# A change to a kernel

A Trainium2 kernel in raw Bass. Each change is traced through the code before it is run; then its result is given, and at the end why.

## The inputs

From the reference program:

~~~python
D_MODEL = 1024
BATCH = 1
SEQ = 256
DEPTH = 2
HEAD_DIM = 64
N_HEADS_SB = 8
N_HEADS_RET = 8
N_HEADS_SWA = 16
N_KV_SWA = 4
WINDOW = 128
Q_BLOCK = 128
RET_CHUNK = 128
ROPE_THETA = 10000.0
N_GROUPS = 4
EXPERTS_PER_GROUP = 8
N_EXPERTS = N_GROUPS * EXPERTS_PER_GROUP
TOP_K_IN_GROUP = 2
D_EXPERT = 512
MOE_BLOCK = 256
EPS = 1e-6
W_SB = N_HEADS_SB * HEAD_DIM
W_RET = N_HEADS_RET * HEAD_DIM
IN_AB = 3 * W_SB + 4 * W_RET
OUT_AB = W_SB + W_RET
W_Q_SWA = N_HEADS_SWA * HEAD_DIM
W_KV_SWA = N_KV_SWA * HEAD_DIM
IN_C = W_Q_SWA + 2 * W_KV_SWA
N_EVEN = (DEPTH + 1) // 2
N_ODD = DEPTH // 2
kernel_name = 'hybrid_sb_retnet_swa_hmoe'
_drawn_inputs = setup_inputs
def setup_inputs(seed: int = 0) -> dict:
    key = jax.random.key(seed)
    ks = jax.random.split(key, 20)
    f32 = jnp.float32
    nrm = lambda k, shape, fan_in: jax.random.normal(k, shape, f32) * (fan_in ** -0.5)
    return {
        'x': jax.random.normal(ks[0], (BATCH, SEQ, D_MODEL), f32),
        'attn_norm_g': 1.0 + 0.02 * jax.random.normal(ks[1], (DEPTH, D_MODEL), f32),
        'ffn_norm_g': 1.0 + 0.02 * jax.random.normal(ks[2], (DEPTH, D_MODEL), f32),
        'w_in_ab': nrm(ks[3], (N_EVEN, D_MODEL, IN_AB), D_MODEL),
        'w_out_ab': nrm(ks[4], (N_EVEN, OUT_AB, D_MODEL), OUT_AB),
        'ret_gn_g': 1.0 + 0.02 * jax.random.normal(ks[5], (N_EVEN, W_RET), f32),
        'w_in_c': nrm(ks[6], (N_ODD, D_MODEL, IN_C), D_MODEL),
        'b_in_c': 0.02 * jax.random.normal(ks[7], (N_ODD, IN_C), f32),
        'sinks': 0.5 * jax.random.normal(ks[8], (N_ODD, N_HEADS_SWA), f32),
        'w_out_c': nrm(ks[9], (N_ODD, W_Q_SWA, D_MODEL), W_Q_SWA),
        'b_out_c': 0.02 * jax.random.normal(ks[10], (N_ODD, D_MODEL), f32),
        'w_group': nrm(ks[11], (DEPTH, D_MODEL, N_GROUPS), D_MODEL),
        'w_expert_router': nrm(ks[12], (DEPTH, D_MODEL, N_EXPERTS), D_MODEL),
        'w_gate': nrm(ks[13], (DEPTH, N_EXPERTS, D_MODEL, D_EXPERT), D_MODEL),
        'w_up': nrm(ks[14], (DEPTH, N_EXPERTS, D_MODEL, D_EXPERT), D_MODEL),
        'w_down': nrm(ks[15], (DEPTH, N_EXPERTS, D_EXPERT, D_MODEL), D_EXPERT),
        'final_norm_g': 1.0 + 0.02 * jax.random.normal(ks[16], (D_MODEL,), f32),
    }
def setup_inputs(seed=0):
    import zlib
    import numpy as np
    out = dict(_drawn_inputs(seed))
    spreads = {}
    factors = {'sinks': 4.896, 'final_norm_g': 2.864}
    for name, (base, spread) in spreads.items():
        noise = np.random.default_rng([zlib.crc32(name.encode()), seed]).standard_normal(out[name].shape)
        drawn = base * np.exp(spread * noise) if base else spread * noise
        out[name] = __import__('jax').numpy.asarray(drawn.astype(out[name].dtype))
    for name, factor in factors.items():
        out[name] = (out[name] * factor).astype(out[name].dtype)
    return out
~~~

## The kernel

This version passes the check below. Parts that the changes do not touch are left out, as marked.

~~~python
from contextlib import ExitStack
import numpy as np
import concourse.bass as bass
from concourse import mybir
F32 = mybir.dt.float32
I32 = mybir.dt.int32
ALU = mybir.AluOpType
ACT = mybir.ActivationFunctionType
AX_X = mybir.AxisListType.X
P = 128
D = 1024
S = 256
NB = S // P
KD = D // P
HD = 64
HALF = 512
DEPTH = 2
SB_HEADS = 8
SB_GROUPS = SB_HEADS // 2
RET_HEADS = 8
TRI = 384
AB_IN = 7
AB_UNITS = AB_IN + 2
SWA_HEADS = 16
KV_HEADS = 4
C_IN = 3
C_UNITS = C_IN + 2
EXPERTS = 32
# ... lines 29 to 32 left out
CAP = 64
# ... lines 34 to 43 left out
def tables(attn_norm_g, ffn_norm_g, ret_gn_g, w_group, w_expert_router):
    f32 = np.float32
    p, c = np.arange(P)[:, None], np.arange(P)[None, :]
    before = (p < c).astype(f32)
# ... lines 48 to 51 left out
    sin2 = np.concatenate([-sin, sin], 1).reshape(NB, P, HD).transpose(1, 0, 2).reshape(P, -1)
    gains = np.stack([attn_norm_g, ffn_norm_g], 1).reshape(2 * DEPTH, P, KD).transpose(1, 0, 2).reshape(P, -1)
    early = np.concatenate([gains, np.eye(P, dtype=f32), before, before - 1, cos2, sin2], 1)
# ... lines 55 to 60 stand in the diff
    router = np.concatenate([w_group, w_expert_router], 2).reshape(DEPTH, P, KD, ROUTER)
    router = router.transpose(1, 0, 2, 3).reshape(P, -1)
    gn_gain = ret_gn_g[0].reshape(4, P).T
    late = np.concatenate([router, gn_gain, swa, np.tile(row, (P, 1))], 1)
    return early.astype(f32), late.astype(f32), decay.reshape(P, -1).astype(f32)
def hybrid_trunk(nc, x, w_in_ab, w_out_ab, w_in_c, b_in_c, sinks, w_out_c, b_out_c, w_gate, w_up, w_down,
                 final_norm_g, early_table, late_table, decay_table, out):
    ctx = ExitStack()
    with ctx:
# ... lines 70 to 77 left out
        hnT = sb("hnT", [P, KD, S])
# ... lines 79 to 93 left out
        def carve(*shape, at=None):
            n = int(np.prod(shape))
            lo = pos[0] if at is None else at
            if at is None:
                pos[0] += n
            assert lo + n <= 16800
            v = arena[:, lo:lo + n]
            if len(shape) == 2:
                v = v.rearrange("p (a b) -> p a b", a=shape[0])
            if len(shape) == 3:
                v = v.rearrange("p (a b c) -> p a b c", a=shape[0], b=shape[1])
            return v
        sb_qT, sb_kT, sb_v = carve(SB_GROUPS, S), carve(SB_GROUPS, S), carve(NB, HALF)
        sb_w = carve(4, TRI)
        r_q, r_k, r_v, r_gate = (carve(NB, HALF) for _ in range(4))
# ... lines 109 to 118 stand in the diff
        c_kT = carve(KV_HEADS, S)
        c_s, c_p, c_pT = carve(2, TRI), carve(2, TRI), carve(2, TRI)
        c_o = carve(NB, D)
        c_min, c_sum, c_den = (carve(SWA_HEADS, NB) for _ in range(3))
        c_bin, c_bout = carve(C_IN * HALF), carve(D)
        c_qT = hnT
        attT = carve(KD, S, at=0)
        pos[0] = 0
        pick, pick_w = carve(NB, P), carve(NB, P)
        xeT = carve(KD, P)
        e_silu, e_h, e_hT = carve(DE), carve(DE), carve(MH, P)
        e_y = carve(D)
        pick_wT = carve(S)
        final_gain = carve(D, at=15700)
        spent = [0]
        def small(*shape):
            n = int(np.prod(shape))
            v = tmp[:, spent[0]:spent[0] + n]
            spent[0] += n
            if len(shape) == 2:
# ... lines 139 to 154 left out
        for table, parts in ((early, EARLY), (late, LATE)):
            lo = 0
# ... lines 157 to 160 left out
        ident, before, neg_from = spot["ident"], spot["before"], spot["neg_from"]
# ... lines 162 to 166 left out
        bank = [ctx.enter_context(nc.psum_tensor(f"bank{i}", [P, HALF], F32)) for i in range(8)]
# ... lines 168 to 176 left out
        normed = sem("normed")
        h_done = sem("h_done")
        out_ready = sem("out_ready")
# ... lines 180 to 191 stand in the diff
        for l in range(DEPTH):
            m = {n: sem(f"m{l}_{n}") for n in (
                "logits", "group_less", "group_exp", "second", "second_exp", "chosen", "ranked", "fullest",
# ... lines 195 to 200 left out
        w_ab_v = w_in_ab[0].rearrange("(p k) n -> p k n", k=KD)
        w_c_v = w_in_c[0].rearrange("(p k) n -> p k n", k=KD)
        wo_ab_v = w_out_ab[0].rearrange("(u c p) n -> u p c n", u=2, p=P)
# ... lines 204 to 209 stand in the diff
            return ring[:, s, :].rearrange("p (c n) -> p c n", c=4)
        def c_slot(u):
            return (AB_UNITS + u) % RING
        def moe_slot(l, j):
            return (AB_UNITS + l * C_UNITS + j) % RING
        def flat(v):
            return v.rearrange("p a b -> p (a b)")
# ... lines 217 to 230 left out
        def of_block(t, b):
            return t[:, b * P:(b + 1) * P]
# ... lines 233 to 237 left out
        def head_rows(t, head, chunk=None):
            off = (head % 2) * HD
            return t[off:off + HD, head // 2 if chunk is None else chunk, :]
# ... lines 241 to 294 left out
        def _(pool):
            steps = [0]
# ... lines 297 to 312 left out
                pool.tensor_tensor(flat(dst), flat(rope_a), flat(rope_b), ALU.add).then_inc(ab["roped"], 1)
# ... lines 314 to 332 left out
            for u in range(C_IN):
                heads = SB_HEADS if u else KV_HEADS
# ... lines 335 to 350 left out
        def _(act):
            steps = [0]
# ... lines 353 to 367 left out
            act.dma_start(flat(decay), decay_table).then_inc(decay_in, 16)
            def evac(u, dst, func, scale):
                act.wait_ge(ab["used"], u + 1)
                for j in range(2):
                    op = act.activation(dst[j], bank[2 * (u % 2) + j][:], func, scale=scale)
                op.then_inc(ab["act_evac"], 1)
            def chunks(t):
                return [flat(t[:, 2 * j:2 * j + 2, :]) for j in range(2)]
            def blocks(t):
                return [t[:, b, :] for b in range(NB)]
# ... lines 378 to 396 left out
            log1p(2)
            evac(5, blocks(r_v), ACT.Copy, 1.0)
# ... lines 399 to 409 stand in the diff
                act.activation(g_exp, g_less, ACT.Exp).then_inc(m["group_exp"], 1)
                act.wait_ge(m["second"], 1)
                act.activation(e_ratio, e_max2, ACT.Exp).then_inc(m["second_exp"], 1)
                def silu(i, first=False):
                    act.wait_ge(m["used"], 3 * i + 1)
                    if not first:
                        act.wait_ge(m["hidden"], i)
                    act.activation(e_silu, bank[6][:], ACT.Silu).then_inc(m["silu"], 1)
                def copy_hidden(i):
                    act.wait_ge(m["h_turned"], i + 1)
                    act.activation(flat(e_hT), bank[6][:], ACT.Copy).then_inc(m["hT"], 1)
                def copy_last(i):
                    act.wait_ge(m["used"], 3 * i)
                    act.activation(e_y[:, HALF:D], bank[5][:], ACT.Copy).then_inc(m["y_high"], 1)
                    act.wait_ge(m["pickT"], i)
                    act.activation(pick_wT, bank[7][:, 0:S], ACT.Copy).then_inc(m["pickT_sb"], 1)
# ... lines 426 to 435 left out
            act.dma_start(sinks_b[:], row_bcast(sinks, SWA_HEADS)).then_inc(bias_in, 16)
            act.dma_start(c_bin, row_bcast(b_in_c, C_IN * HALF)).then_inc(bias_in, 16)
            act.dma_start(c_bout, row_bcast(b_out_c, D)).then_inc(bias_in, 16)
            act.dma_start(final_gain, row_bcast(final_norm_g, D)).then_inc(bias_in, 16)
            experts(0)
            mean_squares(2)
            def turn_in(done, n, dst, banks, scale, signal):
                act.wait_ge(done, n)
                for j in range(2):
                    op = act.activation(flat(dst[:, 2 * j:2 * j + 2, :]), bank[banks[j]][:], ACT.Copy, scale=scale)
                op.then_inc(signal, 1)
            def prob(t):
                act.wait_ge(cc["masked"], t + 1)
                if t >= 2:
                    act.wait_ge(cc["p_turned"], t - 1)
# ... lines 451 to 453 left out
                op.then_inc(cc["prob"], 1)
                if t % 4 == 3:
                    act.wait_ge(cc["sink"], t // 4 + 1)
                    act.activation(c_den[:, t - 3:t + 1, :], c_den[:, t - 3:t + 1, :],
# ... lines 458 to 471 stand in the diff
        @block.tensor
        def _(pe):
            def turn(dst, src):
                return pe.transpose(dst, src, ident)
            def turn_normed(n):
                if n == 0:
                    pe.wait_ge(early_in, 16)
                for b in range(NB):
                    pe.wait_ge(rms_done, NB * n + b + 1)
                    for k in range(KD):
                        op = turn(of_block(bank[4 + 2 * b + k // 4], k % 4), hr[:, b, k, :])
# ... lines 483 to 493 stand in the diff
                s = u % RING
# ... lines 495 to 502 stand in the diff
                else:
                    for c in range(4):
                        for k in range(KD):
                            op = pe.matmul(dst[c // 2][:, (c % 2) * S:(c % 2 + 1) * S],
# ... lines 507 to 525 stand in the diff
                    pe.wait_ge(ones_set, 2)
                for s in range(2):
                    dst, t = bank[4 + 2 * (g % 2) + s], sb_w[:, 2 * (g % 2) + s, :]
                    for cols, src, m in (((0, S), (0, S), neg_from), ((P, S), (S, TRI), neg_ones[:]),
                                         ((S, TRI), (S, TRI), neg_from)):
                        op = pe.matmul(dst[:, cols[0]:cols[1]], m, t[:, src[0]:src[1]], start=False, stop=True,
                                       skip_group_check=True)
                op.then_inc(ab["cum"], 1)
            def stick_values(g):
# ... lines 535 to 549 stand in the diff
            in_proj(2)
            stick_scores(0)
            in_proj(3)
# ... lines 553 to 557 left out
            stick_scores(2)
            in_proj(5)
# ... lines 560 to 614 stand in the diff
                    op = turn(of_block(bank[2 + b], c), r_c[:, b, c * P:(c + 1) * P])
# ... lines 616 to 626 stand in the diff
                for b in range(NB):
                    for k in range(KD):
                        op = pe.matmul(bank[0][:, b * CAP:b * CAP + ROUTER], hnT[:, k, b * P:(b + 1) * P],
# ... lines 630 to 644 left out
                def both(i, kind, dst, lhsT, steps, cols):
                    for s in range(2):
                        pe.wait_ge(m["landed"][2 * kind + s], 16 * (i + 1))
                    unit = [(slot_out if kind == 2 else slot_in)(moe_slot(l, 2 * kind + s)) for s in range(2)]
                    for q in range(steps):
                        for s in range(2):
                            rows = slice(s * CAP, (s + 1) * CAP)
# ... lines 652 to 660 left out
                def combine(i, first=False, last=False):
# ... lines 662 to 664 left out
                    for b in range(NB):
                        for half in range(2):
                            op = pe.matmul(bank[2 * b + half][:], pick_wT[:, b * P:(b + 1) * P],
                                           e_y[:, half * HALF:(half + 1) * HALF], start=first, stop=last,
                                           skip_group_check=True)
                    if last:
                        op.then_inc(m["combined"], 1)
                def pair(i, first=False, second=False, final=False):
# ... lines 673 to 680 left out
                    both(i, 1, bank[7], xeT, KD, slice(0, DE)).then_inc(m["used"], 1)
# ... lines 682 to 696 left out
                    both(i, 2, bank[5], e_hT, MH, slice(HALF, D)).then_inc(m["used"], 1)
# ... lines 698 to 707 left out
                pair(last, final=True)
                turn_weights(n)
                combine(n, last=True)
# ... lines 711 to 727 stand in the diff
                    for b in range(NB):
                        lo = (c % 2) * S + b * P
# ... lines 730 to 795 stand in the diff
        def _(dve):
            steps = [0]
            def link(op):
                steps[0] += 1
                op.then_inc(dve_step, 1)
                dve.wait_ge(dve_step, steps[0])
            def norm(n):
                for b in range(NB):
                    dve.wait_ge(rooted, NB * n + b + 1)
                    if n < 2 * DEPTH:
                        dve.tensor_scalar(hr[:, b].rearrange("p k c -> p c k"),
                                          h[:, b, :].rearrange("p (c k) -> p c k", k=KD), rstd[:, n, b:b + 1], None,
                                          ALU.mult).then_inc(rms_done, 1)
                    else:
                        dve.scalar_tensor_tensor(out=flat(hr[:, b]), in0=h[:, b, :], scalar=rstd[:, n, b:b + 1],
                                                 in1=final_gain, op0=ALU.mult, op1=ALU.mult).then_inc(out_ready, 1)
            def spread_normed(n):
                dve.wait_ge(early_in, 16)
                for b in range(NB):
                    for q in range(2):
                        dve.wait_ge(turned, 4 * n + 2 * b + q + 1)
                        dve.tensor_tensor(hnT[:, 4 * q:4 * q + 4, b * P:(b + 1) * P],
                                          bank[4 + 2 * b + q][:].rearrange("p (k c) -> p k c", k=4),
                                          spread(gains[:, n, 4 * q:4 * q + 4], P), ALU.mult).then_inc(normed, 1)
# ... lines 820 to 834 left out
            def concat(g):
# ... lines 836 to 838 left out
                op.then_inc(ab["cat"], 1)
            def rotate(v):
                dve.wait_ge(ab["used"], 4 + v)
                if v:
                    dve.wait_ge(ab["roped"], v)
                for b in range(NB):
                    src = bank[2 * ((3 + v) % 2) + b][:]
# ... lines 846 to 848 left out
                op.then_inc(ab["rope_mul"], 1)
# ... lines 850 to 862 left out
            dve.wait_ge(ab["rq_turned"], 1)
            for j in range(2):
                op = dve.tensor_copy(flat(r_qT[:, 2 * j:2 * j + 2, :]), bank[2 + j][:])
            op.then_inc(ab["rq"], 1)
# ... lines 867 to 880 stand in the diff
            dve.tensor_reduce(gn_sum[:, 0], by_head[0], AX_X, ALU.add)
            link(dve.tensor_reduce(gn_sum[:, 1], by_head[1], AX_X, ALU.add))
# ... lines 883 to 891 left out
            dve.wait_ge(ab["act_evac"], 5)
            dve.tensor_tensor(flat(r_c), flat(r_c), flat(r_gate), ALU.mult).then_inc(ab["gn"], 1)
# ... lines 894 to 898 left out
            def residual(b, banks):
                for half in range(2):
                    cols = slice(half * HALF, (half + 1) * HALF)
                    op = dve.tensor_tensor(h[:, b, cols], h[:, b, cols], bank[banks[2 * b + half]][:], ALU.add)
                op.then_inc(h_done, 1)
            dve.wait_ge(ab["out"], 1)
            residual(0, OUT_BANKS)
            dve.wait_ge(ab["used"], AB_UNITS)
            residual(1, OUT_BANKS)
            def experts(l):
# ... lines 909 to 951 left out
                rows = rank.rearrange("p b g e -> p b (g e)")
# ... lines 953 to 955 left out
                for j in range(PASSES):
                    cols = slice(j * EXPERTS, (j + 1) * EXPERTS)
# ... lines 958 to 1011 left out
            experts(0)
            norm(2)
            spread_normed(2)
            dve.wait_ge(bias_in, 64)
            link(dve.tensor_scalar(sink_neg[:], sinks_b[:], -1.0, None, ALU.mult))
            for u in range(C_IN):
                heads = SB_HEADS if u else KV_HEADS
                w = heads * HD
                dve.wait_ge(cc["used"], u + 1)
                for b in range(NB):
                    op = dve.tensor_tensor(c_in[:, b, :], bank[2 * (u % 2) + b][:], c_bin[:, C_COLS[u]:C_COLS[u] + HALF],
                                           ALU.add)
                op.then_inc(cc["biased"], 1)
                dve.wait_ge(cc["biased"], u + 1)
                if u == 0:
                    dve.tensor_copy(c_v, c_in[:, :, w:2 * w])
                for b in range(NB):
                    op = dve.tensor_tensor(per_head(c_a[:, b, 0:w], heads), per_head(c_in[:, b, 0:w], heads),
                                           over_heads(cos[:, b, :], heads), ALU.mult)
                link(op)
                dve.wait_ge(cc["rope_swap"], u + 1)
                if u:
                    op = dve.tensor_tensor(c_q[:, :, (u - 1) * HALF:u * HALF], c_a, c_b, ALU.add)
                else:
                    for copy in range(2):
                        for b in range(NB):
                            op = dve.tensor_tensor(
                                c_k[:, b].rearrange("p (h a c) -> p h a c", h=KV_HEADS, a=2)[:, :, copy, :],
                                c_a[:, b, 0:w].rearrange("p (h c) -> p h c", c=HD),
                                c_b[:, b, 0:w].rearrange("p (h c) -> p h c", c=HD), ALU.add)
                op.then_inc(cc["roped"], 1)
            def masked(t):
                dve.wait_ge(cc["scores"], t + 1)
                if t >= 2:
                    dve.wait_ge(cc["prob"], t - 1)
                for b, cols in enumerate((slice(0, P), slice(P, TRI))):
                    op = dve.tensor_tensor_reduce(out=c_s[:, t % 2, cols], in0=bank[4 + t % 2][:, cols],
                                                  in1=swa_mask[:, cols], scale=1.0, scalar=sink_neg[:, t:t + 1],
                                                  op0=ALU.add, op1=ALU.min, accum_out=c_min[:, t, b:b + 1])
                op.then_inc(cc["masked"], 1)
                if t % 4 == 3:
                    dve.wait_ge(cc["masked"], t + 1)
                    dve.tensor_tensor(c_den[:, t - 3:t + 1, :], c_min[:, t - 3:t + 1, :],
                                      spread(sink_neg[:, t - 3:t + 1], NB), ALU.subtract).then_inc(cc["sink"], 1)
            def copy_p(t):
                dve.wait_ge(cc["p_turned"], t + 1)
                if t >= 2:
                    dve.wait_ge(cc["o"], t - 1)
                dve.tensor_copy(c_pT[:, t % 2, :], bank[6 + t % 2][:, 0:TRI]).then_inc(cc["pT"], 1)
            def normalise(g):
                hs = slice(4 * g, 4 * g + 4)
                dve.wait_ge(cc["prob"], 4 * g + 4)
                dve.wait_ge(cc["sink_exp"], g + 1)
                link(dve.tensor_tensor(c_den[:, hs, :], c_den[:, hs, :], c_sum[:, hs, :], ALU.add))
                link(dve.reciprocal(c_den[:, hs, :], c_den[:, hs, :]))
                dve.wait_ge(cc["o"], 4 * g + 4)
                for b in range(NB):
                    op = dve.tensor_tensor(c_o[:, b, g * S:(g + 1) * S].rearrange("p (h e) -> p h e", e=HD),
# ... lines 1070 to 1092 stand in the diff
            norm(4)
_INS = ["x", "w_in_ab", "w_out_ab", "w_in_c", "b_in_c", "sinks", "w_out_c", "b_out_c", "w_gate", "w_up",
        "w_down", "final_norm_g"]
# ... lines 1096 to 1107 left out
~~~

## The check

Each version is built for the chip and then run in the instruction-level simulator with its race detector on. The run must end, and the outputs must be finite and agree with the reference within bounds. A version can fail by a data race, a semaphore race, a deadlock, NaN or inf, wrong values, a read of memory that it has not written, or a refusal by the build. The simulator fills memory that was never written with NaN and refuses most reads of bytes that still belong to an earlier tile.

## Change 1, to the kernel above

~~~diff
--- before.py
+++ after.py
@@ -55,6 +55,7 @@
     log_g = np.log(f32(1.0) - f32(2.0) ** (f32(-5.0) - np.arange(RET_HEADS, dtype=f32)))
     ahead = np.arange(S, dtype=f32)[None, None, :] - np.arange(P, dtype=f32)[:, None, None]
     decay = np.where(ahead >= 0, np.exp(log_g[None, :, None] * np.maximum(ahead, 0)), 0) * HD ** -0.5
+    decay = np.concatenate([decay, decay[:, :, 0:P]], 2)
     diag = np.where(c <= p, 0, BIG)
     swa = np.concatenate([diag, np.where(c > p, 0, BIG), diag], 1)
     row = np.concatenate([np.arange(CAP), np.arange(GROUPS, 0, -1), np.arange(PER_GROUP, 0, -1)])
@@ -109,10 +110,11 @@
         rope_a, rope_b = carve(NB, HALF), carve(NB, HALF)
         r_w = carve(2, TRI)
         catT = carve(KD, S)
-        decay = carve(RET_HEADS, S)
+        decay = carve(RET_HEADS, TRI)
         r_qT = hnT[:, 0:4, :]
         r_kT = hnT[:, 4:8, :]
         r_c, r_sq = rope_a, rope_b
+        r_oT = r_sq.rearrange("p b c -> p (b c)").rearrange("p (c n) -> p c n", c=4)
         pos[0] = 0
         c_q, c_k, c_v = carve(NB, D), carve(NB, KV_HEADS * 2 * HD), carve(NB, KV_HEADS * HD)
         c_in, c_a, c_b = carve(NB, HALF), carve(NB, HALF), carve(NB, HALF)
@@ -180,12 +182,13 @@
         out_done = sem("out_done")
         ab = {n: sem("ab_" + n) for n in (
             "used", "act_evac", "rope_mul", "roped", "z", "log1p", "softplus", "cum", "expw",
-            "weights", "av", "cat", "rq_turned", "rk_turned", "rq", "rk", "inner", "decayed", "ret_o",
+            "weights", "av", "cat", "rq_turned", "rk_turned", "rq", "rk", "inner", "decayed", "ret_o", "oT", "ret_turned",
             "gn", "gn_var", "gn_root", "gn_turned", "gn_cat", "out")}
         ab_landed = [sem(f"ab_landed{i}") for i in range(RING)]
         cc = {n: sem("c_" + n) for n in (
             "used", "biased", "rope_swap", "roped", "k_turned", "k", "q_turned", "q", "scores", "masked",
-            "prob", "sink", "sink_exp", "p_turned", "pT", "o", "o_norm", "o_turned", "att_act", "att_dve",
+            "prob", "sink", "sink_exp", "p_turned", "pT", "o", "o_norm", "low_turned", "att_low", "high_turned",
+            "att_high_act", "att_high_dve",
             "out", "bias_h")}
         c_landed = [sem(f"c_landed{i}") for i in range(C_UNITS)]
         moe = []
@@ -204,6 +207,7 @@
         wo_c_v = w_out_c[0].rearrange("(u c p) n -> u p c n", u=2, p=P)
         C_COLS = [2 * HALF, 0, HALF]
         OUT_BANKS = [0, 1, 6, 7]
+        C_OUT_BANKS = [2, 3, 6, 7]
         def slot_in(s):
             return ring[:, s, :].rearrange("p (k n) -> p k n", k=KD)
         def slot_out(s):
@@ -399,11 +403,14 @@
             stick_weights(2)
             log1p(3)
             stick_weights(3)
-            evac(6, blocks(r_gate), ACT.Silu, 1.0)
             act.wait_ge(ab["rk_turned"], 1)
             for j in range(2):
-                op = act.activation(flat(r_kT[:, 2 * j:2 * j + 2, :]), bank[4 + j][:], ACT.Copy)
+                op = act.activation(flat(r_kT[:, 2 * j:2 * j + 2, :]), bank[2 + j][:], ACT.Copy)
             op.then_inc(ab["rk"], 1)
+            evac(6, blocks(r_gate), ACT.Silu, 1.0)
+            for j in range(2):
+                act.wait_ge(ab["ret_o"], 2 * j + 2)
+                act.activation(flat(r_oT[:, 2 * j:2 * j + 2, :]), bank[4 + j][:], ACT.Copy).then_inc(ab["oT"], 1)
             def experts(l):
                 m = moe[l]
                 act.wait_ge(m["group_less"], 1)
@@ -458,14 +465,20 @@
                                    ACT.Exp).then_inc(cc["sink_exp"], 1)
             turn_in(cc["k_turned"], 1, c_kT, (6, 7), 1.0, cc["k"])
             turn_in(cc["q_turned"], 1, c_qT[:, 0:4, :], (4, 5), -(HD ** -0.5), cc["q"])
+            def low(b):
+                act.wait_ge(cc["low_turned"], b + 1)
+                act.activation(attT[:, 0:4, b * P:(b + 1) * P], bank[1][:].rearrange("p (c n) -> p c n", c=4),
+                               ACT.Copy).then_inc(cc["att_low"], 1)
             for t in range(SWA_HEADS):
-                if t == 6:
+                if t == 8:
                     turn_in(cc["q_turned"], 2, c_qT[:, 4:8, :], (2, 3), -(HD ** -0.5), cc["q"])
+                if t == 14:
+                    low(0)
                 prob(t)
-            for b in range(NB):
-                act.wait_ge(cc["o_turned"], 2 * b + 2)
-                act.activation(attT[:, 4:8, b * P:(b + 1) * P], bank[3 + 2 * b][:].rearrange("p (c n) -> p c n", c=4),
-                               ACT.Copy).then_inc(cc["att_act"], 1)
+            low(1)
+            act.wait_ge(cc["high_turned"], 1)
+            act.activation(attT[:, 4:8, 0:P], bank[4][:].rearrange("p (c n) -> p c n", c=4),
+                           ACT.Copy).then_inc(cc["att_high_act"], 1)
             mean_squares(3)
             experts(1)
             mean_squares(4)
@@ -483,11 +496,11 @@
                         if k % 4 == 3:
                             op.then_inc(turned, 1)
                 pe.wait_ge(normed, 4 * (n + 1))
-            def project(dst, unit):
-                for b in range(NB):
-                    for k in range(KD):
-                        op = pe.matmul(dst[b][:], hnT[:, k, b * P:(b + 1) * P], unit[:, k, :],
-                                       start=(k == 0), stop=(k == KD - 1))
+            def project(dst, unit, steps=range(NB * KD)):
+                for step in steps:
+                    b, k = divmod(step, KD)
+                    op = pe.matmul(dst[b][:], hnT[:, k, b * P:(b + 1) * P], unit[:, k, :],
+                                   start=(k == 0), stop=(k == KD - 1))
                 return op
             turn_normed(0)
             def in_proj(u):
@@ -495,8 +508,8 @@
                 pe.wait_ge(ab_landed[s], 16 * (u // RING + 1))
                 if u in (2, 3, 4):
                     pe.wait_ge(ab["act_evac"], u - 1)
-                if u in (5, 6):
-                    pe.wait_ge(ab["rope_mul"], u - 4)
+                if u == 5:
+                    pe.wait_ge(ab["rope_mul"], 1)
                 dst = bank[2 * (u % 2):2 * (u % 2) + 2]
                 if u >= 2:
                     op = project(dst, slot_in(s))
@@ -507,19 +520,19 @@
                                            slot_in(s)[:, k, c * P:(c + 1) * P], hnT[:, k, :],
                                            start=(k == 0), stop=(k == KD - 1))
                 op.then_inc(ab["used"], 1)
-            def triangle(dst, kT, qT):
-                pe.matmul(dst[:, 0:S], kT[:, 0:P], qT, start=True, stop=True, skip_group_check=True)
-                return pe.matmul(dst[:, S:TRI], kT[:, P:S], qT[:, P:S], start=False, stop=True,
-                                 skip_group_check=True)
+            def triangles(dst, kT, qT, pair):
+                heads = [(dst[s], head_rows(kT, 2 * pair + s), head_rows(qT, 2 * pair + s)) for s in range(2)]
+                for d, k, q in heads:
+                    pe.matmul(d[:, 0:S], k[:, 0:P], q, start=True, stop=True, skip_group_check=True)
+                for d, k, q in heads:
+                    op = pe.matmul(d[:, S:TRI], k[:, P:S], q[:, P:S], start=False, stop=True, skip_group_check=True)
+                return op
             def stick_scores(g):
                 if g == 0:
                     pe.wait_ge(ab["act_evac"], 2)
                 if g >= 2:
                     pe.wait_ge(ab["cat"], g - 1)
-                for s in range(2):
-                    head = 2 * g + s
-                    op = triangle(bank[4 + 2 * (g % 2) + s], head_rows(sb_kT, head), head_rows(sb_qT, head))
-                op.then_inc(ab["z"], 1)
+                triangles(bank[4 + 2 * (g % 2):6 + 2 * (g % 2)], sb_kT, sb_qT, g).then_inc(ab["z"], 1)
             def stick_sums(g):
                 pe.wait_ge(ab["softplus"], 2 * g + 2)
                 if g == 0:
@@ -535,15 +548,12 @@
                 pe.wait_ge(ab["weights"], 2 * g + 2)
                 if g == 0:
                     pe.wait_ge(ab["act_evac"], 3)
-                for s in range(2):
-                    head = 2 * g + s
-                    t = sb_w[:, 2 * (g % 2) + s, :]
-                    rows = slice(s * HD, (s + 1) * HD)
-                    v = [sb_v[:, b, head * HD:(head + 1) * HD] for b in range(NB)]
-                    lo, hi = (bank[4 + 2 * (g % 2) + b][rows, TRI:HALF] for b in range(NB))
-                    pe.matmul(lo, v[0], t[:, 0:P], start=True, stop=True)
-                    pe.matmul(hi, v[0], t[:, P:S], start=True, stop=False)
-                    op = pe.matmul(hi, v[1], t[:, S:TRI], start=False, stop=True)
+                for b, cols, to in ((0, slice(0, P), 0), (0, slice(P, S), 1), (1, slice(S, TRI), 1)):
+                    for s in range(2):
+                        head = 2 * g + s
+                        op = pe.matmul(bank[4 + 2 * (g % 2) + to][s * HD:(s + 1) * HD, TRI:HALF],
+                                       sb_v[:, b, head * HD:(head + 1) * HD], sb_w[:, 2 * (g % 2) + s, cols],
+                                       start=(b == 0), stop=(b == to))
                 op.then_inc(ab["av"], 1)
             in_proj(0)
             in_proj(1)
@@ -560,55 +570,64 @@
             stick_values(1)
             stick_sums(2)
             stick_scores(3)
-            in_proj(6)
+            def turn_r(src):
+                for c in range(4):
+                    for b in range(NB):
+                        lo = (c % 2) * S + b * P
+                        op = turn(bank[2 + c // 2][:, lo:lo + P], src[:, b, c * P:(c + 1) * P])
+                return op
+            pe.wait_ge(ab_landed[0], 32)
+            pe.wait_ge(ab["rope_mul"], 2)
+            project(bank[0:2], slot_in(0), range(0, 10))
+            pe.wait_ge(ab["act_evac"], 4)
+            pe.wait_ge(ab["roped"], 2)
+            turn_r(r_q).then_inc(ab["rq_turned"], 1)
             stick_values(2)
             stick_sums(3)
-            pe.wait_ge(ab["act_evac"], 4)
-            pe.wait_ge(ab["roped"], 2)
-            for c in range(4):
-                for b in range(NB):
-                    op = turn(bank[2 + c // 2][:, (c % 2) * S + b * P:(c % 2) * S + (b + 1) * P],
-                              r_q[:, b, c * P:(c + 1) * P])
-            op.then_inc(ab["rq_turned"], 1)
-            pe.wait_ge(ab["cat"], 3)
-            for c in range(4):
-                for b in range(NB):
-                    op = turn(bank[4 + c // 2][:, (c % 2) * S + b * P:(c % 2) * S + (b + 1) * P],
-                              r_k[:, b, c * P:(c + 1) * P])
-            op.then_inc(ab["rk_turned"], 1)
+            project(bank[0:2], slot_in(0), range(10, 16)).then_inc(ab["used"], 1)
+            pe.wait_ge(ab["rq"], 1)
+            turn_r(r_k).then_inc(ab["rk_turned"], 1)
             stick_values(3)
-            def inner(head):
-                if head == 0:
-                    pe.wait_ge(ab["rq"], 1)
+            def inner(pair):
+                if pair == 0:
                     pe.wait_ge(ab["rk"], 1)
-                if head >= 2:
-                    pe.wait_ge(ab["decayed"], head - 1)
-                triangle(bank[2 + head % 2], head_rows(r_kT, head),
-                         head_rows(r_qT, head)).then_inc(ab["inner"], 1)
-            def ret_values(head):
-                pe.wait_ge(ab["decayed"], head + 1)
-                t = r_w[:, head % 2, :]
-                cols = slice(head * HD, (head + 1) * HD)
-                pe.matmul(bank[4][:, cols], t[:, 0:P], r_v[:, 0, cols], start=True, stop=True)
-                pe.matmul(bank[5][:, cols], t[:, P:S], r_v[:, 0, cols], start=True, stop=False)
-                pe.matmul(bank[5][:, cols], t[:, S:TRI], r_v[:, 1, cols], start=False,
-                          stop=True).then_inc(ab["ret_o"], 1)
+                else:
+                    pe.wait_ge(ab["decayed"], 2 * pair)
+                triangles(bank[2:4], r_kT, r_qT, pair).then_inc(ab["inner"], 1)
+            def ret_values(pair):
+                pe.wait_ge(ab["decayed"], 2 * pair + 2)
+                if pair == 0:
+                    pe.wait_ge(ab["cat"], 3)
+                for b, frm, to in ((0, slice(0, S), slice(0, S)), (1, slice(S, TRI), slice(P, S))):
+                    for s in range(2):
+                        head = 2 * pair + s
+                        dst = bank[4 + pair // 2][s * HD:(s + 1) * HD, (pair % 2) * S:(pair % 2 + 1) * S]
+                        op = pe.matmul(dst[:, to], r_v[:, b, head * HD:(head + 1) * HD], r_w[:, s, frm],
+                                       start=(b == 0), stop=(b == 1), skip_group_check=True)
+                op.then_inc(ab["ret_o"], 1)
+            def out_proj(t, banks, b, unit, part, steps=range(8)):
+                for step in steps:
+                    half, c = step // 4, 4 * part + step % 4
+                    op = pe.matmul(bank[banks[2 * b + half]][:], t[:, c, b * P:(b + 1) * P],
+                                   unit[:, c % 4, half * HALF:(half + 1) * HALF], start=(c == 0), stop=(c == KD - 1))
+                return op
             inner(0)
-            for head in range(1, RET_HEADS):
-                inner(head)
-                ret_values(head - 1)
-            ret_values(RET_HEADS - 1)
-            def out_proj(t, c, b, half, unit):
-                return pe.matmul(bank[OUT_BANKS[2 * b + half]][:], t[:, c, b * P:(b + 1) * P],
-                                 unit[:, c % 4, half * HALF:(half + 1) * HALF], start=(c == 0), stop=(c == KD - 1))
             pe.wait_ge(ab_landed[1], 32)
             pe.wait_ge(ab["act_evac"], 5)
-            pe.wait_ge(ab["cat"], 4)
+            for pair in range(4):
+                if pair < 3:
+                    inner(pair + 1)
+                ret_values(pair)
+                if pair == 0:
+                    pe.wait_ge(ab["cat"], 4)
+                out_proj(catT, OUT_BANKS, 0, slot_out(1), 0, range(pair, pair + 1))
+            pe.wait_ge(ab["oT"], 2)
             for b in range(NB):
-                for half in range(2):
-                    for c in range(4):
-                        op = out_proj(catT, c, b, half, slot_out(1))
-            op.then_inc(ab["used"], 1)
+                for c in range(4):
+                    op = turn(of_block(bank[2 + b], c), r_oT[:, c, b * P:(b + 1) * P])
+            op.then_inc(ab["ret_turned"], 1)
+            out_proj(catT, OUT_BANKS, 0, slot_out(1), 0, range(4, 8))
+            out_proj(catT, OUT_BANKS, 1, slot_out(1), 0).then_inc(ab["used"], 1)
             pe.wait_ge(ab["gn"], 1)
             for b in range(NB):
                 for c in range(4):
@@ -616,11 +635,8 @@
             op.then_inc(ab["gn_turned"], 1)
             pe.wait_ge(ab_landed[2], 32)
             pe.wait_ge(ab["gn_cat"], 1)
-            for b in range(NB):
-                for half in range(2):
-                    for c in range(4, 8):
-                        op = out_proj(catT, c, b, half, slot_out(2))
-                op.then_inc(ab["out"] if b == 0 else ab["used"], 1)
+            out_proj(catT, OUT_BANKS, 0, slot_out(2), 1).then_inc(ab["out"], 1)
+            out_proj(catT, OUT_BANKS, 1, slot_out(2), 1).then_inc(ab["used"], 1)
             def experts(l):
                 m = moe[l]
                 pe.wait_ge(late_in, 16)
@@ -711,17 +727,16 @@
             turn_normed(1)
             experts(0)
             turn_normed(2)
-            for u in range(C_IN):
+            for u in range(2):
                 pe.wait_ge(c_landed[u], 16)
-                if u == 2:
-                    pe.wait_ge(cc["biased"], 1)
-                project(bank[2 * (u % 2):2 * (u % 2) + 2], slot_in(c_slot(u))).then_inc(cc["used"], 1)
-            pe.wait_ge(cc["roped"], 1)
-            for c in range(4):
-                for b in range(NB):
-                    op = turn(bank[6 + c // 2][:, (c % 2) * S + b * P:(c % 2) * S + (b + 1) * P],
-                              c_k[:, b, c * P:(c + 1) * P])
-            op.then_inc(cc["k_turned"], 1)
+                project(bank[2 * u:2 * u + 2], slot_in(c_slot(u))).then_inc(cc["used"], 1)
+                if u == 0:
+                    pe.wait_ge(cc["roped"], 1)
+                    for c in range(4):
+                        for b in range(NB):
+                            op = turn(bank[6 + c // 2][:, (c % 2) * S + b * P:(c % 2) * S + (b + 1) * P],
+                                      c_k[:, b, c * P:(c + 1) * P])
+                    op.then_inc(cc["k_turned"], 1)
             def turn_q(j, banks):
                 pe.wait_ge(cc["roped"], j + 2)
                 for c in range(4):
@@ -730,66 +745,104 @@
                         op = turn(bank[banks[c // 2]][:, lo:lo + P],
                                   c_q[:, b, j * HALF + c * P:j * HALF + (c + 1) * P])
                 op.then_inc(cc["q_turned"], 1)
-            turn_q(0, (4, 5))
-            def swa_scores(t):
-                if t < 2:
+            def high_q(lo, hi):
+                return project(bank[0:2], slot_in(c_slot(2)), range(lo, hi))
+            def swa_scores(pair):
+                if pair == 0:
                     pe.wait_ge(cc["k"], 1)
                     pe.wait_ge(cc["q"], 1)
                 else:
-                    pe.wait_ge(cc["masked"], t - 1)
-                if t == SWA_HEADS // 2:
+                    pe.wait_ge(cc["masked"], 2 * pair)
+                if pair == SWA_HEADS // 4:
                     pe.wait_ge(cc["q"], 2)
-                qT, kT = head_rows(c_qT, t), head_rows(c_kT, t, t // 4)
-                dst = bank[4 + t % 2]
-                pe.matmul(dst[:, 0:P], qT[:, 0:P], kT[:, 0:P], start=True, stop=True)
-                pe.matmul(dst[:, P:TRI], qT[:, P:S], kT, start=True, stop=True).then_inc(cc["scores"], 1)
-            def turn_p(t):
-                pe.wait_ge(cc["prob"], t + 1)
-                if t >= 2:
-                    pe.wait_ge(cc["pT"], t - 1)
-                for j in range(3):
-                    op = turn(of_block(bank[6 + t % 2], j), c_p[:, t % 2, j * P:(j + 1) * P])
-                op.then_inc(cc["p_turned"], 1)
-            def swa_values(t):
-                g = t // 4
-                pe.wait_ge(cc["pT"], t + 1)
-                if t == 0:
+                heads = [(bank[4 + s], head_rows(c_qT, 2 * pair + s), head_rows(c_kT, s, pair // 2)) for s in range(2)]
+                for dst, qT, kT in heads:
+                    pe.matmul(dst[:, 0:P], qT[:, 0:P], kT[:, 0:P], start=True, stop=True)
+                for dst, qT, kT in heads:
+                    pe.matmul(dst[:, P:TRI], qT[:, P:S], kT, start=True, stop=True).then_inc(cc["scores"], 1)
+            def turn_p(pair):
+                for t in (2 * pair, 2 * pair + 1):
+                    pe.wait_ge(cc["prob"], t + 1)
+                    if t >= 2:
+                        pe.wait_ge(cc["pT"], t - 1)
+                    for j in range(3):
+                        op = turn(of_block(bank[6 + t % 2], j), c_p[:, t % 2, j * P:(j + 1) * P])
+                    op.then_inc(cc["p_turned"], 1)
+            def swa_values(pair):
+                g = pair // 2
+                if pair == 0:
                     pe.wait_ge(cc["biased"], 3)
-                if t % 4 == 0 and g >= 2:
-                    pe.wait_ge(cc["o_norm"], g - 1)
-                pT, dst, cols = c_pT[:, t % 2, :], bank[g % 2], slice(g * HD, (g + 1) * HD)
-                lo, hi = (dst[:, b * S + (t % 4) * HD:b * S + (t % 4 + 1) * HD] for b in range(NB))
-                pe.matmul(lo, pT[:, 0:P], c_v[:, 0, cols], start=True, stop=True)
-                pe.matmul(hi, pT[:, P:S], c_v[:, 0, cols], start=True, stop=False)
-                pe.matmul(hi, pT[:, S:TRI], c_v[:, 1, cols], start=False, stop=True).then_inc(cc["o"], 1)
-            for t in range(SWA_HEADS + 3):
-                if t < SWA_HEADS:
-                    swa_scores(t)
-                if 2 <= t < SWA_HEADS + 2:
-                    turn_p(t - 2)
-                if t >= 3:
-                    swa_values(t - 3)
-                if t == 3:
-                    turn_q(1, (2, 3))
+                if pair == 4:
+                    pe.wait_ge(cc["o_norm"], 1)
+                if pair == 6:
+                    pe.wait_ge(cc["att_low"], 2)
+                for t in (2 * pair, 2 * pair + 1):
+                    pe.wait_ge(cc["pT"], t + 1)
+                    pT, dst, cols = c_pT[:, t % 2, :], bank[g % 2], slice(g * HD, (g + 1) * HD)
+                    lo, hi = (dst[:, b * S + (t % 4) * HD:b * S + (t % 4 + 1) * HD] for b in range(NB))
+                    pe.matmul(lo, pT[:, 0:P], c_v[:, 0, cols], start=True, stop=True)
+                    pe.matmul(hi, pT[:, P:S], c_v[:, 0, cols], start=True, stop=False)
+                    pe.matmul(hi, pT[:, S:TRI], c_v[:, 1, cols], start=False, stop=True).then_inc(cc["o"], 1)
+            def turn_low(b):
+                if b == 0:
+                    pe.wait_ge(cc["o_norm"], 2)
+                else:
+                    pe.wait_ge(cc["att_low"], 1)
+                for c in range(4):
+                    op = turn(of_block(bank[1], c), c_o[:, b, c * P:(c + 1) * P])
+                op.then_inc(cc["low_turned"], 1)
+            def out_low(lo, hi):
+                return out_proj(attT, C_OUT_BANKS, 0, slot_out(c_slot(3)), 0, range(lo, hi))
+            pe.wait_ge(c_landed[2], 16)
+            pe.wait_ge(cc["biased"], 1)
+            high_q(0, 7)
+            turn_q(0, (4, 5))
+            high_q(7, 9)
+            swa_scores(0)
+            high_q(9, 12)
+            swa_scores(1)
+            turn_p(0)
+            high_q(12, 16).then_inc(cc["used"], 1)
+            swa_scores(2)
+            turn_p(1)
+            swa_values(0)
+            swa_scores(3)
+            turn_p(2)
+            swa_values(1)
+            turn_q(1, (2, 3))
+            swa_scores(4)
+            turn_p(3)
+            swa_values(2)
+            swa_scores(5)
+            turn_p(4)
+            swa_values(3)
+            swa_scores(6)
+            turn_p(5)
+            swa_values(4)
+            swa_scores(7)
+            turn_p(6)
+            turn_low(0)
+            swa_values(5)
+            pe.wait_ge(c_landed[3], 16)
+            pe.wait_ge(cc["att_low"], 1)
+            out_low(0, 2)
+            turn_low(1)
+            turn_p(7)
+            out_low(2, 5)
+            swa_values(6)
+            out_low(5, 8)
+            swa_values(7)
+            out_proj(attT, C_OUT_BANKS, 1, slot_out(c_slot(3)), 0).then_inc(cc["used"], 1)
             pe.wait_ge(cc["o_norm"], 4)
             for b in range(NB):
-                for c in range(KD):
-                    op = turn(of_block(bank[2 + 2 * b + c // 4], c % 4), c_o[:, b, c * P:(c + 1) * P])
-                    if c % 4 == 3:
-                        op.then_inc(cc["o_turned"], 1)
-            for part in range(2):
-                pe.wait_ge(c_landed[C_IN + part], 16)
-                if part == 0:
-                    pe.wait_ge(cc["att_dve"], 2)
-                else:
-                    pe.wait_ge(cc["att_act"], 2)
-                for b in range(NB):
-                    for half in range(2):
-                        for c in range(4 * part, 4 * part + 4):
-                            op = out_proj(attT, c, b, half, slot_out(c_slot(C_IN + part)))
-                    if part and b == 0:
-                        op.then_inc(cc["out"], 1)
-                op.then_inc(cc["used"], 1)
+                for c in range(4):
+                    op = turn(of_block(bank[4 + b], c), c_o[:, b, (4 + c) * P:(5 + c) * P])
+                op.then_inc(cc["high_turned"], 1)
+            pe.wait_ge(c_landed[4], 16)
+            pe.wait_ge(cc["att_high_act"], 1)
+            out_proj(attT, C_OUT_BANKS, 0, slot_out(c_slot(4)), 1).then_inc(cc["out"], 1)
+            pe.wait_ge(cc["att_high_dve"], 1)
+            out_proj(attT, C_OUT_BANKS, 1, slot_out(c_slot(4)), 1).then_inc(cc["used"], 1)
             turn_normed(3)
             experts(1)
         @block.vector
@@ -867,14 +920,13 @@
             concat(3)
             dve.wait_ge(decay_in, 16)
             for head in range(RET_HEADS):
-                dve.wait_ge(ab["inner"], head + 1)
+                dve.wait_ge(ab["inner"], head // 2 + 1)
                 if head >= 2:
-                    dve.wait_ge(ab["ret_o"], head - 1)
-                dve.tensor_tensor(r_w[:, head % 2, 0:S], bank[2 + head % 2][:, 0:S], decay[:, head, :], ALU.mult)
-                dve.tensor_tensor(r_w[:, head % 2, S:TRI], bank[2 + head % 2][:, S:TRI], decay[:, head, 0:P],
+                    dve.wait_ge(ab["ret_o"], head // 2)
+                dve.tensor_tensor(r_w[:, head % 2, :], bank[2 + head % 2][:, 0:TRI], decay[:, head, :],
                                   ALU.mult).then_inc(ab["decayed"], 1)
-            dve.wait_ge(ab["ret_o"], RET_HEADS)
-            by_head = [bank[4 + b][:].rearrange("p (h e) -> p h e", e=HD) for b in range(NB)]
+            dve.wait_ge(ab["ret_turned"], 1)
+            by_head = [bank[2 + b][:].rearrange("p (h e) -> p h e", e=HD) for b in range(NB)]
             heads_of = [t.rearrange("p b (h e) -> p (b h) e", e=HD) for t in (r_c, r_sq)]
             sums = gn_sum.rearrange("p b h -> p (b h)")
             rs = gn_rstd.rearrange("p b h -> p (b h)")
@@ -1070,23 +1122,23 @@
                                            bank[g % 2][:, b * S:(b + 1) * S].rearrange("p (h e) -> p h e", e=HD),
                                            spread(c_den[:, hs, b], HD), ALU.mult)
                 op.then_inc(cc["o_norm"], 1)
-            for t in range(SWA_HEADS + 3):
-                if t < SWA_HEADS:
-                    masked(t)
-                if 2 <= t < SWA_HEADS + 2:
-                    copy_p(t - 2)
-                if t >= 7 and t % 4 == 3:
-                    normalise((t - 7) // 4)
+            for pair in range(SWA_HEADS // 2 + 1):
+                if pair < SWA_HEADS // 2:
+                    masked(2 * pair)
+                    masked(2 * pair + 1)
+                if pair > 0:
+                    copy_p(2 * pair - 2)
+                    copy_p(2 * pair - 1)
+                if pair >= 4 and pair % 2 == 0:
+                    normalise(pair // 2 - 2)
             normalise(3)
-            for b in range(NB):
-                dve.wait_ge(cc["o_turned"], 2 * b + 1)
-                dve.tensor_copy(attT[:, 0:4, b * P:(b + 1) * P],
-                                bank[2 + 2 * b][:].rearrange("p (c n) -> p c n", c=4)).then_inc(cc["att_dve"], 1)
+            dve.wait_ge(cc["high_turned"], 2)
+            dve.tensor_copy(attT[:, 4:8, P:S], bank[5][:].rearrange("p (c n) -> p c n", c=4)).then_inc(cc["att_high_dve"], 1)
             dve.wait_ge(cc["bias_h"], 1)
             dve.wait_ge(cc["out"], 1)
-            residual(0, OUT_BANKS)
+            residual(0, C_OUT_BANKS)
             dve.wait_ge(cc["used"], C_UNITS)
-            residual(1, OUT_BANKS)
+            residual(1, C_OUT_BANKS)
             norm(3)
             spread_normed(3)
             experts(1)
~~~

### Trace

1. Hunks in order.
   - `tables`: `decay` widened to 384 columns per head.
   - carves: `decay = carve(RET_HEADS, TRI)`; `r_oT` is a view of `r_sq`.
   - semaphores: `oT`, `ret_turned`, `low_turned`, `att_low`, `high_turned`, `att_high_act`, `att_high_dve`; new `C_OUT_BANKS`.
   - scalar: the `r_kT` copy reads banks 2,3 and precedes `evac(6)`; `oT` copies from banks 4,5; `low(b)`; `turn_in` for the second q half at t == 8.
   - tensor, layer 0: `project` takes `steps`; `triangles` interleaves head pairs; `stick_values` reordered; unit 6 split into steps 0-9 and 10-15; retention output transposed in banks 4,5, then turned to banks 2,3; `out_proj` with banks.
   - tensor, layer 1: k turn after unit 0; unit 2 split by `high_q`; paired scores and values; early low half of the output.
   - vector: one decay multiply per head; `by_head` on banks 2,3; paired loop; residual banks.

2. Space. Elements: 3 × 1024 + 1536 + 4096 + 2048 + 768 + 2048 = 13568 before `decay`; plus 8 × 384 = 3072 gives 16640. The assert bound is 16800, so 160 elements (640 bytes) remain. The carve fits.

3. Does `final_gain` at 15700..16724 now overlap `decay` (13568..16640)? Yes, in 15700..16640. Its DMA comes next to that of `c_bout`, at 13664..14688, which already lay over the old `decay`. Some of the waits before those DMAs are in lines 426 to 435, left out. No fault can be claimed.

4. Decay values. The added columns are `decay[:, :, 0:P]`, the same ones that the old second multiply read as `decay[:, head, 0:P]`. The single multiply covers `[0:TRI]` of bank 2 + head % 2, all written by `triangles`. It closes on equal values.

5. Retention output. `ret_values(0)`: `r_v[:, 0, 0:64]` is stationary and `r_w[:, 0, 0:256]` moving, giving 64 × 256 in rows 0-63 of bank 4; head 1 goes to rows 64-127. The second round adds at columns 128..255. Pair 1 starts at columns 256..511 with `start=True`, which clears bits in that bank's quadrants; the Trainium skill's PSUM page says bits and not data are cleared, and pair 0 has finished. Pair 3 ends bank 5 likewise. `oT` copies wait `ret_o` 2 and 4, the values after pairs 1 and 3. The turn gives [token, channel] in banks 2,3, as `by_head` expects. Sound.

6. `r_oT` lies on `rope_b`. The pool's last read there raises `roped` to 2, on which PE waits before `turn_r(r_q)`; the scalar engine waits on `ret_o`, later in PE order. DVE touches `r_sq` only after `ret_turned`. Ordered.

7. Unit 6 split. Which buffers do its late steps read? `project` uses `hnT[:, k, b * P:(b + 1) * P]` with `b, k = divmod(step, KD)`. First part: steps 0..9, that is b=0 k=0..7, then b=1 k=0,1. Then `turn_r(r_q).then_inc(ab["rq_turned"], 1)`, `stick_values(2)`, `stick_sums(3)`, and steps 10..15: b=1, k=2..7.
   The carve line reads `r_qT = hnT[:, 0:4, :]`. DVE does `dve.wait_ge(ab["rq_turned"], 1)` and copies into `r_qT[:, 2 * j:2 * j + 2, :]`, so j=1 writes chunks 2 and 3, all 256 columns. Steps 10 and 11 read chunks 2 and 3, columns 128..255: the same bytes.

8. Does another wait hold the DVE copy until step 11? Between `rq_turned` and the copy, the only printed wait is that one. PE's `pe.wait_ge(ab["rq"], 1)` comes after step 15 and orders only later PE work. DVE lines 850 to 862 precede the copy and are left out; a wait there on `used` 7 would order it, so this place stays strong but not fully closed on printed lines. `r_kT` (chunks 4..7) is written after `rk_turned`, which follows step 15, so that half is safe.

9. Layer 1 has the same shape: `c_qT = hnT` is unchanged. PE order: `high_q(0, 7)`, `turn_q(0, (4, 5))` ending in `q_turned` = 1, `high_q(7, 9)`, `swa_scores(0)`, `high_q(9, 12)`, `swa_scores(1)`, `turn_p(0)`, `high_q(12, 16)`. Step 8 reads b=1, k=0: `hnT[:, 0, 128:256]`. Steps 9, 10, 11 read chunks 1, 2, 3 at the same columns.
   The scalar engine runs `turn_in(cc["q_turned"], 1, c_qT[:, 0:4, :], (4, 5), ...)`, whose body is `act.wait_ge(done, n)` and two copies into chunks 0-1 and 2-3. All of these lines are printed. Nothing after `q_turned` = 1 gates them, while step 8 follows `turn_q` on PE. Step 8 and the scalar write of chunk 0 are unordered.

10. Steps 9..11 in detail. `swa_scores(0)` does `pe.wait_ge(cc["q"], 1)`, so by then chunks 0..3 certainly hold scaled queries. Steps 9, 10, 11 then multiply query values as if they were normed activations. Block 1 of the upper query half would be finite and wrong on every schedule, though step 8's unordered access is reached earlier. The second query half (chunks 4..7) is written only after `q_turned` 2, past step 15.

11. `attT` at 0 covers `c_q`. `low(0)` writes it after `low_turned` 1; the last `c_q` reads are in `turn_q(1, ...)`, earlier on PE. Closed by that order.

12. Paired scores. For pair 7 `pe.wait_ge(cc["masked"], 14)` covers heads 12 and 13, the previous users of banks 4 and 5. The two heads sit in different row halves and write different banks. `swa_values` at pair 6 waits `att_low` 2, which frees bank 1 after the low turns. No deadlock: `low(0)` at t == 14 needs `turn_low(0)`, issued after `turn_p(6)`, whose `prob` waits stop at 14, that is t = 13; `turn_p(7)` comes after `turn_low(1)`, needing only `att_low` 1, and `low(1)` is not needed until pair 6. Bank 1 is read under `o_norm` 2 before its turn. Closed.

13. Weighing. Step 9 is an unordered read and write of `hnT` shown wholly by printed lines; step 7 is very likely a second, earlier instance. The clobbered operands of step 10 would give wrong values if the run went on, but the race detector meets the unordered accesses first. The forecast is a data race on `hnT`, between the split projection's reads and the query copy into its alias.

Verdict before the run: it fails with a data race (chance of passing: 3 in 100).

### Result

The version failed with a data race.

~~~text
RaceCondition: Single-core race (core 0)
WRITE(hnT) without proper synchronization with prior op READ(hnT) which is PE instruction #221, but this WRITE is only synchronized with PE instructions through #220.
Prior Instruction I-891 :  PE Matmult out=[dt.float32@bank1_set:[[512, 128], [1, 512]]] in=[dt.float32@ring_set+1024:[[24576, 128], [1, 512]], dt.float32@hnT_set+640:[[2048, 128], [1, 128]]] start_tensor_calc=False stop_tensor_calc=False tile_size=(128, 128) tile_position=(0, 0) 
Current Instruction I-2349 : DVE TensorCopy out=[dt.float32@hnT_set+512:[[2048, 128], [1, 512]]] in=[dt.float32@bank3_set:[[512, 128], [1, 512]]]  update:S[ab_rq]++1
~~~

## Trying a fix

Step 7 found it: hnT_set+640 is chunk 2, column 128, step 10's operand, PE #221; the DVE copy into hnT_set+512, chunks 2 and 3, is ordered only through #220. Every chunk 0..3 read must precede its query turn, in step 9's layer too.

~~~diff
--- before.py
+++ after.py
@@ -499,5 +499,5 @@
             def project(dst, unit, steps=range(NB * KD)):
                 for step in steps:
-                    b, k = divmod(step, KD)
+                    b, k = step // 4 % NB, 4 * (step // 8) + step % 4
                     op = pe.matmul(dst[b][:], hnT[:, k, b * P:(b + 1) * P], unit[:, k, :],
                                    start=(k == 0), stop=(k == KD - 1))
@@ -796,12 +796,11 @@
             pe.wait_ge(c_landed[2], 16)
             pe.wait_ge(cc["biased"], 1)
-            high_q(0, 7)
+            high_q(0, 8)
             turn_q(0, (4, 5))
-            high_q(7, 9)
+            high_q(8, 10)
             swa_scores(0)
-            high_q(9, 12)
+            high_q(10, 16).then_inc(cc["used"], 1)
             swa_scores(1)
             turn_p(0)
-            high_q(12, 16).then_inc(cc["used"], 1)
             swa_scores(2)
             turn_p(1)
~~~

Steps 0..7 now read chunks 0..3 for both blocks, so after either query turn only chunks 4..7 are read. A hidden deadlock also goes: swa_scores(1) waited for masked 2, while DVE first needs used 3 for its third projection unit, signalled later on PE. Both banks hold open sums between the parts, each with its own start and stop. Left-out waits remain the main risk. Chance of passing: 84 in 100.

The patched version passed the check.

The pass shows that the simulator reported no race or deadlock in this run, for these inputs; no chip ran it. The patch cures the fault: both splits stay, though the last four steps of unit 2 now stand before `swa_scores(1)` and `turn_p(0)` instead of after them. No run tested either hunk alone. "every chunk 0..3 read must precede" is too strong: delaying or relocating the copy would also do. "only chunks 4..7 are read" holds for the projections; the scores read chunks 0..3.

## Why change 1 failed

Before the change the alias was safe because `in_proj(6)` finished before the q turns. The rule comes from the Trainium skill's architecture overview: engines run in parallel and only semaphores order them. A chip could overwrite normed activations before the matmul reads them, so the harm is real. A second rule: work that must finish before another engine can raise a signal may not stand, in its own engine's queue, behind the wait for that signal.

The trace in hindsight. Step 7 decided it, naming steps 10 and 11 against the j=1 copy. Step 8 left open the unseen vector lines; the result shows that their waits do not reach step 10. Step 3 also named left-out lines.

Step 12 is false: "No deadlock". At u=2 the vector loop waits `cc["used"]` 3 before any `masked`; PE gives that after `swa_scores(1)`, which waits `cc["masked"]` 2. That cycle is certain from the printed lines (not run); the patched version puts `high_q(10, 16)` with its signal before `swa_scores(1)`.

Step 13 is false for the same reason: "would give wrong values if the run went on"; it would hang at `swa_scores(1)`. In step 10 the sentence "would be finite and wrong on every schedule" falls with it: `high_q(12, 16)` comes after that wait, so block 1 of the upper query half is never completed.

The second race, of step 9, is sound (not run), and so is step 10's finding that its reads after `cc["q"]` 1 meet query values; the patched version removes both by reading chunks 0..3 before `turn_q(0, (4, 5))`.

To carry over. When a projection is split around a signal that lets another engine write an alias of its input, list the chunks that the late steps still read and check them against that write. Also check that the waits moved between the pieces do not need the projection's own completion.
